# A change to a kernel

A Trainium2 kernel in raw Bass. Each change is traced through the code before it is run; then its result is given, and at the end why.

## The inputs

From the reference program:

~~~python
D_MODEL = 1024
BATCH = 1
SEQ = 1024
DEPTH = 1
CTX_LEN = 256
GRID_W = 64
MIX_WIDTH = D_MODEL
HY_WIDTH = MIX_WIDTH // 2
HG_WIDTH = MIX_WIDTH - HY_WIDTH
HG_HEADS = 4
HG_HEAD_DIM = HG_WIDTH // HG_HEADS
HY_ORDER = 2
HY_SHORT = 3
HY_BANDS = 16
HY_POS_DIM = 2 * HY_BANDS + 1
HY_FILTER_HIDDEN = 64
HY_DECAY_TARGET = 1e-2
HY_FAST_DECAY = 0.3
HY_SLOW_DECAY = 1.5
HY_WINDOW_SHIFT = 0.05
CHUNK = 64
N_EXPERTS = 16
CAPACITY_FACTOR = 2
EXPERT_FF = 2 * D_MODEL
IN_COLS = 3 * HY_WIDTH + 5 * HG_WIDTH
EPS = 1e-6
DEPTH_2 = 2
MIX_W = D_MODEL
FOURIER_W = MIX_W // 4
FOURIER_GROUPS = 4
FOURIER_GD = FOURIER_W // FOURIER_GROUPS
POOL_W = MIX_W // 4
POOL_WINDOWS = (2, 4, 8, 16)
POOL_GD = POOL_W // len(POOL_WINDOWS)
ATTN_W = MIX_W - FOURIER_W - POOL_W
QK_DIM = 64
V_DIM = 2 * QK_DIM
N_HEADS = ATTN_W // V_DIM
QK_W = N_HEADS * 2 * QK_DIM
Q_BLOCK = 128
ROPE_THETA = 10000.0
A_OFF = 0
B_OFF = A_OFF + FOURIER_W
Q_OFF = B_OFF + POOL_W
K_OFF = Q_OFF + QK_W
def setup_inputs(seed=0):
    out = dict(first_inputs(seed))
    for name, value in second_inputs(seed + 1).items():
        if name != "x":
            out[name + "_2"] = value
    return out
def setup_inputs(seed=0):
    import zlib
    import numpy as np
    out = dict(_drawn_inputs(seed))
    spreads = {}
    factors = {'ctx': 8.0,
     'c_ctx': 8.0,
     'hy_conv_b': 5.138,
     'hy_pos_b1': 3.801,
     'hy_freq1': 8.0,
     'hy_pos_b2': 3.218,
     'hy_freq2': 8.0,
     'hy_norm_g': 5.101,
     'hg_lb': 5.534,
     'hg_norm_g': 7.145,
     'norm2_g': 4.88,
     'ctx_2': 2.706,
     'norm_g_2': 4.217,
     'qk_norm_g_2': 8.0,
     'lam_vecs_2': 8.0,
     'subln_g_2': 7.177}
    for name, (base, spread) in spreads.items():
        noise = np.random.default_rng([zlib.crc32(name.encode()), seed]).standard_normal(out[name].shape)
        drawn = base * np.exp(spread * noise) if base else spread * noise
        out[name] = jnp.asarray(drawn.astype(out[name].dtype))
    for name, factor in factors.items():
        out[name] = (out[name] * factor).astype(out[name].dtype)
    return out
~~~

## The kernel

This version passes the check below. Parts that the changes do not touch are left out, as marked.

~~~python
import math
from contextlib import ExitStack, contextmanager
import concourse.bass as bass
import numpy as np
from concourse import mybir
F32 = mybir.dt.float32
F32R = mybir.dt.float32r
BF16 = mybir.dt.bfloat16
U32 = mybir.dt.uint32
ALU = mybir.AluOpType
ACT = mybir.ActivationFunctionType
AX = mybir.AxisListType.X
P = 128
D = 1024
# ... lines 15 to 18 left out
NC_ = CTX // P
TOK = SEQ + CTX
BANK = 512
GRID = 64
EPS = 1e-6
HY = 512
HG_HEADS = 4
# ... lines 26 to 38 left out
QK = 64
class Chain:
    def __init__(self, sem):
        self.sem, self.n = sem, 0
# ... lines 43 to 48 left out
        self.sem, self.base = sem, 0
    def at(self, k):
        return self.base + 16 * k
    def close(self, k):
        self.base += 16 * k
class Core:
    def __init__(self, nc, io, tap):
        self.nc, self.io, self.tap = nc, io, tap
# ... lines 57 to 61 left out
        self.load = [Lane(self.sem(f"load_done_{i}")) for i in range(12)]
# ... lines 63 to 72 left out
    def keep(self, name, shape, dt=F32):
        return self.stack.enter_context(self.nc.sbuf_tensor(name, shape, dt))
class Stage:
    def __init__(self, core, name):
        self.core, self.nc, self.name = core, core.nc, name
# ... lines 78 to 82 left out
    def sb(self, name, shape, dt=F32):
        return self.stack.enter_context(self.nc.sbuf_tensor(f"{self.name}_{name}", shape, dt))
# ... lines 85 to 88 left out
        core = self.core
# ... lines 90 to 93 left out
    def dma_sem(self, name):
        return self.core.sem(f"{self.name}_{name}")
    @contextmanager
    def block(self):
        core = self.core
        mine, core.used_sems = core.used_sems, []
# ... lines 100 to 114 left out
        self.high, self.low = st.sb(name + "_high", shape, F32R), st.sb(name + "_low", shape, F32R)
# ... lines 116 to 122 left out
    at, n = {}, 0
    for name, k in vec:
        at[name] = n
        n += k
    return at, n
AT_A, N_A = offsets(VEC_A)
# ... lines 129 to 134 left out
    nc, io = core.nc, core.io
# ... lines 136 to 142 left out
        silu_all, silu = core.silu, Parts(st, "silu", [P, 32])
        raw = [st.sb(f"raw{i}", [P, KD, BANK]) for i in range(RING)]
# ... lines 145 to 148 left out
        bias = st.sb("bias", [2, nc_])
# ... lines 150 to 152 left out
        high, low = st.sem("high"), st.sem("low")
# ... lines 154 to 267 left out
class Vectors:
    FIRST, STEPS, SLOTS, DONE = 10, 4, 4, 6
    COLS, ROWS = (6, 7, 8, 9), (4, 5, 10, 11)
    def __init__(self, core, st, whole, x, junk):
        self.core, self.nc = core, core.nc
        self.jobs = [("col", g) for g in self.COLS] + [("row", g) for g in self.ROWS] + [("late", i) for i in range(LATE_EARLY)]
        self.N, self.NC, self.NR = len(self.jobs), len(self.COLS), len(self.ROWS)
        self.raw = [st.sb(f"vec{i}", [P, KD // 2, BANK]) for i in range(self.SLOTS)]
# ... lines 276 to 278 left out
        self.bias = [x[1 + r // 2][0:2, r % 2 * BANK:(r % 2 + 1) * BANK] for r in range(4)]
# ... lines 280 to 290 left out
        j, half = divmod(h, 2)
# ... lines 292 to 296 left out
        src = (late_weights(self.core, g, k, k + KD // 2) if kind == "late" else
               self.core.io["ada_w"][0, k * P:(k + KD // 2) * P, g * BANK:(g + 1) * BANK].rearrange("(k p) n -> p k n", p=P))
        pool.dma_start(self.raw[h % self.SLOTS][:, :, :], src).then_inc(self.loaded[h % self.SLOTS], 16)
    def load_biases(self, sp):
        for to, g in self.bias_of:
# ... lines 302 to 349 left out
        core, c0 = self.core, 4 * self.COLS[0]
# ... lines 351 to 385 left out
    def close(self):
        for r in range(2):
            self.kept[r].close((self.N - self.NC) // 2)
class NextRows:
    STEPS, SLOTS, FINISH = 4, 4, 5
    def __init__(self, core, st, x, whole, spent, banks):
        self.core, self.nc = core, core.nc
        self.N = len(LATE) - LATE_MID
        self.raw = [t.rearrange("p (k n) -> p k n", n=BANK) for t in x]
# ... lines 395 to 438 left out
        to, a = self.bank[j % 2][0:2, :], self.acc[j % 2]
# ... lines 440 to 457 left out
        self.core, self.nc = core, core.nc
# ... lines 459 to 463 left out
        io = self.core.io
# ... lines 465 to 487 left out
        for part in (TWO_PI_HI, TWO_PI_LO):
# ... lines 489 to 493 left out
    def keep(self, sp):
        sp.wait_ge(self.sines, 2)
        sp.dma_start(self.core.hy_wave, self.wave).then_inc(self.kept, 16)
# ... lines 497 to 499 left out
        self.core, self.nc = core, core.nc
        self.raw = [st.sb(f"raw{i}", [P, KD, BANK]) for i in range(self.RING)]
# ... lines 502 to 531 left out
    def close(self):
        for r in range(self.RING):
            self.lane[r].close(len(range(r, self.N - LATE_EARLY, self.RING)))
        for r in range(self.ROWS):
            self.kept[r].close(len(range(r, self.N - LATE_EARLY, self.ROWS)))
def stage_front(core, name, segs, order, groups, rope=None, space=None, late=None, given=None, follow=False, mod=None,
                ahead=None, filter_inputs=None, vectors=False):
    nc, io = core.nc, core.io
    tiles = [None] * (NT + NC_)
    for src, sc, sh, t0 in segs:
# ... lines 542 to 563 left out
    RX, RS, NB, KP = 4, 6, 4, 4
# ... lines 565 to 581 left out
                junk = st.sb("junk", [P, D])[:, :]
# ... lines 583 to 586 left out
        ss, rms, rstd = st.sb("ss", [P, n]), st.sb("rms", [P, n]), st.sb("rstd", [P, n])
        bank = st.banks(8)
        (rms_done, xn_done, turned, out_a, out_v, split, done, copied_a, copied_v, high, low, w_free) = (
            st.sem(k) for k in ("rms", "xn", "turned", "out_a", "out_v", "split", "product", "copied_a", "copied_v",
                                "high", "low", "w_free"))
# ... lines 592 to 650 left out
                def load_w(g, p):
                    if g:
                        sp.wait_ge(low, KD * (g - 1) + 2 * p + 2)
                    load_front_weights(core, sp, raw, groups[g][0], p)
# ... lines 655 to 762 left out
                def keep(t):
                    pool.wait_ge(rescaled, t - FIRST + 1)
                    pool.dma_start(core.x2[(t - FIRST) * P:(t - FIRST + 1) * P, :], x2[t % 2]).then_inc(core.store[t % 2].sem, 16)
# ... lines 766 to 1114 left out
        self.raw = [rest[:, i * SEQ:(i + 1) * SEQ] for i in range(HY_RAW)]
# ... lines 1116 to 1125 left out
    raw, lane = hyena_raw(core, i)
# ... lines 1127 to 1129 left out
    nc, raw = core.nc, hyena_raw(core, i)[0]
# ... lines 1131 to 1136 left out
    half = SEQ // 2
    add, sub = core.hyena_start.fold[n % 2]
# ... lines 1139 to 1143 left out
def stage_filter(core, name="filter"):
    nc, io = core.nc, core.io
    HF = NT // 2
    RS = 6
    with Stage(core, name) as st:
# ... lines 1149 to 1153 left out
        w_high, w_low = (st.sb(k, [P, 2, 2, HY], F32R) for k in ("w_high", "w_low"))
# ... lines 1155 to 1167 left out
        core.hyena_start = start = HyenaStart(core)
# ... lines 1169 to 1171 left out
        with st.block() as block:
# ... lines 1173 to 1272 left out
            def _(dve):
# ... lines 1274 to 1311 left out
                def scale(i):
# ... lines 1313 to 1363 left out
class HgrnHead:
    def __init__(self, region):
        TL = NT + NC_
        at = [0]
# ... lines 1368 to 1374 left out
        self.x_flat = take(2 * TL * P)
# ... lines 1376 to 1387 left out
def stage_hyena(core, name="hyena"):
    nc, io = core.nc, core.io
# ... lines 1390 to 1393 left out
    with Stage(core, name) as st:
# ... lines 1395 to 1399 left out
        at = [0]
# ... lines 1401 to 1407 left out
        head = core.hgrn_head = HgrnHead(forward)
# ... lines 1409 to 1444 left out
        with st.block() as block:
            @block.sync
            def _(sp):
# ... lines 1448 to 1450 left out
                for i in range(HY_EARLY + 1, 3 * CH):
                    if i in tables:
                        src, dst, loaded = tables[i]
# ... lines 1454 to 1505 left out
            def _(act):
# ... lines 1507 to 1514 left out
                def head_forward_logs(act):
                    act.wait_ge(hg_f, 2)
                    nc.scalar.activation(head.gates[:, :, :], head.f[0], ACT.Ln).then_inc(hg_log_f, 1)
                    for d in range(2):
                        nc.scalar.activation(head.kx[d], head.kh[d], ACT.Ln,
                                             scale=core.lb[:, 1, d * 4:d * 4 + 1]).then_inc(hg_log_k, 1)
# ... lines 1521 to 1553 left out
                def side_term(i, r):
                    w0, b0 = AT_A["hy_conv_w"], AT_A["hy_conv_b"]
                    if r == 0:
# ... lines 1557 to 1560 left out
                        nc.scalar.activation(mix[i], hyena_raw(core, i)[0], ACT.Identity,
                                             scale=core.col_a[:, w0 + 12 + i:w0 + 12 + i + 1], bias=core.col_a[:, b0 + i:b0 + i + 1])
# ... lines 1563 to 1565 left out
                    last = nc.scalar.activation(sides(i)[r - 1], raw, ACT.Copy,
                                                scale=core.col_a[:, w0 + 12 * j + i:w0 + 12 * j + i + 1])
# ... lines 1568 to 1579 left out
                def square(c):
                    act.wait_ge(y_done, c + 1)
                    core.act(act, nc.scalar.activation(mix[CH + c][:, :], mix[2 * CH + c][:, :], ACT.Square))
                    nc.scalar.activation(mix[c][:, :], mix[2 * CH + c][:, :], ACT.Copy,
                                         scale=core.col_a[:, AT_A["hy_norm_g"] + c:AT_A["hy_norm_g"] + c + 1]
# ... lines 1585 to 1636 left out
            def _(pe):
# ... lines 1638 to 1652 left out
                def forward(n, c0, c1):
# ... lines 1654 to 1662 left out
                    for half, to in ((1, odd), (0, even)):
                        more = half == 0 and s == 0
# ... lines 1665 to 1744 left out
            def _(dve):
# ... lines 1746 to 1759 left out
                def part(n):
# ... lines 1761 to 1912 left out
def stage_hgrn(core, name="hgrn"):
    nc, io = core.nc, core.io
    H, TL = HG_HEADS, NT + NC_
    ORDER = [[NT + c for c in range(NC_)] + list(range(NT)), [NT + c for c in reversed(range(NC_))] + list(reversed(range(NT)))]
    STEPS = TL - 1
    SB = 4
    NSB = -(-2 * STEPS // SB)
    RIDERS = {(0, 1): (None, 0), (1, 0): (0, 1), (1, 1): (1, 2), (2, 0): (2, 3), (2, 1): (3, 4), (3, 0): (4, None)}
# ... lines 1921 to 1926 stand in the diff
        S = [[st.sb(f"s{d}{i}", [P, NT, P]) for d in range(2)] for i in range(2)]
        R = [st.sb("r0", [P, NP, UT, P])]
        head = core.hgrn_head
        st.sb("head", [P, 8 * SEQ + 16 * HY])
        sides = lambda ap: ap.rearrange("p (d t c) -> p d t c", d=2, c=P)
        z, gates, carry = head.z, head.gates, head.carry
        X, KX = sides(head.x_flat), sides(head.kx_flat)
        k1, ksum, kh, whole1, last1 = head.k1, [head.ksum], head.kh, head.whole1, head.last1
        q_ = [head.q.rearrange("p (t c) -> p t c", c=P)]
        s0, ob = head.rest[:, 0:P], [head.rest[:, (1 + i) * P:(2 + i) * P] for i in range(2)]
        dec = [head.dec, [st.sb(f"dec{d}", [P, TL])[:, :] for d in range(2)]]
        ksum.append(st.sb("ksum1", [P, NT, P])[:, :, :])
        q_.append(st.sb("q1", [P, NT, P])[:, :, :])
        R.append(st.sb("r1", [P, NP, UT, P]))
        qh = [[st.sb(f"qh{d}{i}", [P, NT, P]) for d in range(2)] for i in range(2)]
        kt = [st.sb(f"kt{i}", [P, SB, P]) for i in range(2)]
# ... lines 1943 to 1945 left out
        (inputs, qscaled, fdone, gdone, xdone, ddk, ek, khd, turned, kts, ds, sdone, dd, ed,
         rd, prod, maskd, odone, ocopied) = (st.sem(x) for x in (
             "inputs", "q_scaled", "f", "log_f", "x", "carry_exponent", "carry_exp",
             "carried", "turned", "kt", "ds", "state", "exponent", "exp", "level", "product", "masked", "o", "o_copied"))
        log_k = st.sem("log_k")
# ... lines 1951 to 1956 stand in the diff
        def halves(tile, side, l, u):
# ... lines 1958 to 1973 left out
        with st.block() as block:
            @block.sync
            def _(sp):
# ... lines 1977 to 1992 left out
                load_z(1)
# ... lines 1994 to 1999 stand in the diff
                        sp.dma_start(core.hg_o[t * P:(t + 1) * P, h * P:(h + 1) * P], ob[n % 4][:, :]
                                     ).then_inc(core.hstore[n % 4].sem, 16)
                        if t == UT + 1 and h + 2 < H:
# ... lines 2003 to 2008 stand in the diff
            @block.scalar
            def _(act):
                def forget_gates(h, d):
                    c = d * 4 + h
                    act.wait_ge(core.load[d].sem, core.load[d].at(h))
                    act.wait_ge(turned, NSB * (h - 1) + (STEPS - 1) // SB + 1 if d == 0 else NSB * h)
                    core.act(act, nc.scalar.activation(kh[d][:, :, :], z[d][:, :].rearrange("p (t c) -> p t c", c=P),
                                                       ACT.Sigmoid, scale=-1.0))
                    core.act(act, nc.scalar.activation(z[d][:, :], z[d][:, :], ACT.Sigmoid))
                    nc.scalar.activation(z[d][:, :], z[d][:, :], ACT.Identity, bias=core.lb[:, 0, c:c + 1],
                                         scale=core.lb[:, 1, c:c + 1]).then_inc(fdone, 1)
                def queries(h):
                    act.wait_ge(core.load[2 + h % 2].sem, core.load[2 + h % 2].at((h + 1) // 2))
                    core.act(act, nc.scalar.activation(q_[h % 2][:, :, :], q_[h % 2][:, :, :], ACT.Silu))
                    nc.scalar.activation(q_[h % 2][:, :, :], q_[h % 2][:, :, :], ACT.Copy, scale=float(P) ** -0.5).then_inc(qscaled, 1)
                def forward_logs(h):
# ... lines 2025 to 2028 left out
                    for d in range(2):
                        nc.scalar.activation(KX[:, d, :, :], kh[d][:, :, :], ACT.Ln,
                                             scale=core.lb[:, 1, d * 4 + h:d * 4 + h + 1]).then_inc(log_k, 1)
# ... lines 2032 to 2054 left out
                def kt_copy(h, k):
                    n = h * NSB + k
                    m = len(batch(k))
                    act.wait_ge(turned, n + 1)
                    if n >= 2:
                        act.wait_ge(ds, n - 1)
                    nc.scalar.activation(kt[n % 2][:, 0:m, :], bank[turn_bank(n)][:, 0:m * P].rearrange("p (s k) -> p s k", k=P),
                                         ACT.Copy).then_inc(kts, 1)
                def o_copy(h, t):
                    n = h * NT + t
                    act.wait_ge(odone, n + 1)
# ... lines 2066 to 2071 stand in the diff
                kt_copy(0, 0)
                for j in range(6, 10):
# ... lines 2074 to 2077 left out
                for k in range(2, NSB):
# ... lines 2079 to 2081 left out
                for h in range(H):
                    u, more = 2 * h, h + 1 < H
# ... lines 2084 to 2106 left out
                    if more:
# ... lines 2108 to 2114 left out
                    if more:
                        kt_copy(h + 1, 3)
# ... lines 2117 to 2123 stand in the diff
            @block.tensor
            def _(pe):
                def turn(h, k):
                    n = h * NSB + k
                    if h:
                        pe.wait_ge(khd, 2 * h + batch(k)[-1] // STEPS + 1)
                    if n >= 2:
                        pe.wait_ge(kts, n - 1 if n < NSB else n)
                    for j, s in enumerate(batch(k)):
# ... lines 2133 to 2136 left out
                def state(h, k):
# ... lines 2138 to 2146 left out
                    last.then_inc(ds, 1)
# ... lines 2148 to 2196 left out
            def _(dve):
# ... lines 2198 to 2206 left out
                def sums(h, d):
# ... lines 2208 to 2220 left out
                    dve.wait_ge(turned, NSB * (h - 1) + (STEPS - 1) // SB + 1 if d == 0 else NSB * h)
# ... lines 2222 to 2248 left out
                def carry_state(h, k):
                    n = h * NSB + k
                    dve.wait_ge(ds, n + 1)
# ... lines 2252 to 2283 left out
                for h in range(H):
                    u, more = 2 * h, h + 1 < H
# ... lines 2286 to 2356 left out
        for j in range(4):
            core.hstore[j].close(H * NT // 4)
def stage_mix_norm(core, raw, yo, hT, logits, name="mixout"):
    nc, io = core.nc, core.io
    H = HG_HEADS
    WP = 4
    RY, RX = 3, 4
    with Stage(core, name) as st:
        o_ = [st.sb(f"o{i}", [P, H, P])[:, :, :] for i in range(2)]
        g_ = [st.sb(f"g{i}", [P, BANK])[:, :] for i in range(2)]
        o, g = [core.out_first[0]] + [o_[t % 2] for t in range(1, NT)], [core.out_first[1]] + [g_[t % 2] for t in range(1, NT)]
        og = [st.sb(f"og{i}", [P, H, P]) for i in range(2)]
        ss, rms = st.sb("ss", [P, NT, H]), st.sb("rms", [P, NT, H])
        xss, xrms = st.sb("xss", [P, NT]), st.sb("xrms", [P, NT])
        yT = hT
# ... lines 2372 to 2378 stand in the diff
        rw = st.sb("rw", [P, KD, E])
        bank = st.banks(7)
        routing, routed, hyena_rest = st.sem("routing"), st.sem("routed"), st.sem("hyena_rest")
        hyena, gain, rooted, silu, gated, turned, placed, done, added, w_high, w_low, y_high, y_low = (
            st.sem(k) for k in ("hyena", "gain", "rooted", "silu", "gated", "turned", "placed", "product", "added",
                                "w_high", "w_low", "y_high", "y_low"))
        xrooted, xnormed, xturned, out_a, out_v = (st.sem(k) for k in ("x_rooted", "x_normed", "x_turned", "out_a", "out_v"))
        sc, sh = core.sc[2], core.mod1[:, 24:32, 0]
        with st.block() as block:
            @block.sync
            def _(sp):
# ... lines 2390 to 2396 left out
                def residual(t):
                    if t >= RX:
                        sp.wait_ge(xturned, 2 * (t - RX) + 2)
                        sp.wait_ge(core.store[4 + t % RX].sem, core.store[4 + t % RX].at(t // RX))
# ... lines 2401 to 2421 stand in the diff
                with nc.allow_non_contiguous_dma(reason="64-byte rows"):
                    sp.dma_start(rw[:, :, :], io["router_w"][0].rearrange("(k p) e -> p k e", p=P)).then_inc(routing, 16)
# ... lines 2424 to 2426 left out
                    residual(t)
# ... lines 2428 to 2434 stand in the diff
                    act.wait_ge(core.load[t % 2].sem, core.load[t % 2].at(t // 2 + 1))
# ... lines 2436 to 2444 stand in the diff
                    nc.scalar.activation(g[t], g[t], ACT.Silu).then_inc(silu, 1)
                def place(t):
                    act.wait_ge(turned, t + 1)
                    nc.scalar.activation(yT[:, 4:8, t * P:(t + 1) * P],
# ... lines 2449 to 2454 stand in the diff
                    nc.scalar.activation(y[t % RY].high[:, :, :], yT[:, :, t * P:(t + 1) * P], ACT.Copy).then_inc(y_high, 1)
                def measure(t):
                    act.wait_ge(added, 2 * t + 2)
                    core.act(act, nc.scalar.activation(junk, x1[t % RX], ACT.Square, accum_out=xss[:, t:t + 1]))
                    nc.scalar.activation(xrms[:, t:t + 1], xss[:, t:t + 1], ACT.Sqrt, bias=core.eps[:, 0:1],
                                         scale=1.0 / D).then_inc(xrooted, 1)
                def modulate(t):
                    act.wait_ge(xturned, 2 * t + 1)
                    for k in range(4):
# ... lines 2464 to 2472 stand in the diff
                        place(0)
                    if p == 1:
                        head(1)
                for t in range(NT + 2):
# ... lines 2477 to 2482 left out
                    if t + 2 < NT:
                        head(t + 2)
            @block.tensor
            def _(pe):
# ... lines 2487 to 2513 left out
                turn(0)
# ... lines 2515 to 2521 stand in the diff
                            pe.wait_ge(added, n - 1)
# ... lines 2523 to 2528 stand in the diff
                        last.then_inc(done, 1)
# ... lines 2530 to 2539 left out
            @block.vector
# ... lines 2541 to 2553 stand in the diff
                    dve.wait_ge(core.load[4 + t % RX].sem, core.load[4 + t % RX].at(t // RX + 1))
                    if t >= RX:
                        dve.wait_ge(core.store[t % RX].sem, core.store[t % RX].at(t // RX))
                    for half in range(2):
                        n = 2 * t + half
                        c = slice(half * BANK, (half + 1) * BANK)
# ... lines 2560 to 2579 left out
                for p in range(WP):
                    dve.wait_ge(w_high, p + 1)
                    raw_, hi, lo = w_piece(p)
                    nc.vector.tensor_tensor(lo, raw_, hi.bitcast(F32), ALU.subtract).then_inc(w_low, 1)
# ... lines 2584 to 2593 left out
                    if t < NT:
                        results(t)
# ... lines 2596 to 2602 stand in the diff
                for t in range(NT + 1):
                    if t + 1 < NT:
                        low(t + 1)
# ... lines 2606 to 2611 left out
                for j in range(2 * RX):
                    pool.wait_ge(core.store[j].sem, core.store[j].at(NT // RX))
# ... lines 2614 to 2620 stand in the diff
            core.store[j].close(NT // RX)
FG = FF // BANK
UNITS = 3 * FG
def load_piece(core, sp, raw, n):
    e, i = divmod(n, UNITS)
    if i < 2 * FG:
        side, r = divmod(i, 4)
        which, part = divmod(r, 2)
        w = core.io["exp_w3" if which else "exp_w1"][0][e]
        src = w[part * BANK:(part + 1) * BANK, side * D:(side + 1) * D]
    else:
        q = i - 2 * FG
        src = core.io["exp_w2"][0][e][q * BANK:(q + 1) * BANK, :]
    sp.dma_start(raw[n % len(raw)][:, :].rearrange("p (k n) -> p k n", n=D), src.rearrange("(k p) n -> p k n", p=P)
                 ).then_inc(core.load[n % len(raw)].sem, 16)
def stage_router(core, scores, raw, late, first, name="router"):
    nc, io = core.nc, core.io
    ROUNDS, HT, RH = CAP // 8, NT // 2, 4
    with Stage(core, name) as st:
# ... lines 2640 to 2660 left out
        with st.block() as block:
# ... lines 2662 to 2740 left out
            def _(act):
# ... lines 2742 to 2746 left out
                for s in range(2):
                    x, hi, _ = first.half(raw, s)
                    nc.scalar.activation(hi, x, ACT.Copy).then_inc(first.high, 1)
# ... lines 2750 to 2756 left out
            def _(dve):
# ... lines 2758 to 2792 left out
                nc.vector.tensor_tensor(lo, x, hi.bitcast(F32), ALU.subtract).then_inc(first.low, 1)
# ... lines 2794 to 2817 left out
def stage_moe(core, raw, yo, first, late, follow, name="moe"):
    nc, io = core.nc, core.io
    RW, RP = len(raw), 3
    with Stage(core, name) as st:
# ... lines 2822 to 2826 left out
        high, low = first.high, first.low
# ... lines 2828 to 2832 left out
        core.last_scatter = last_scatter
        (gain, w_used, xplaced, silu, hidden, hturn, hhigh, hplaced, yout) = (
            st.sem(k) for k in ("gain", "w_used", "x_placed", "silu", "hidden",
# ... lines 2836 to 2839 left out
        with st.block() as block:
# ... lines 2841 to 2882 left out
            def _(pe):
# ... lines 2884 to 2893 left out
                def up_piece(e, i):
                    side, r = divmod(i, 4)
                    which, part = divmod(r, 2)
# ... lines 2897 to 3046 left out
        for dst, src in zip(core.head_parts, (core.q_parts, core.k_high, core.k_low)):
            sp.dma_start(dst[:, m, :].bitcast(F32), src[m, :, :]).then_inc(core.load[2 + m].sem, 16)
    sp.dma_start(core.head_v[:, :, :], core.v_tok[:, 0:P].rearrange("(t p) c -> p t c", p=P)).then_inc(core.load[0].sem, 16)
def stage_attend(core, l, tiles_q, y_att, ahead, name):
    nc, io = core.nc, core.io
    TL = NT + NC_
    items = [(h, t, 0 if t < NT else NT, TL) for h in range(HEADS2) for t in tiles_q]
    N = len(items)
    LAG, PAIR = 3, 2
# ... lines 3056 to 3068 left out
    with Stage(core, name) as st:
# ... lines 3070 to 3083 left out
        with st.block() as block:
# ... lines 3085 to 3107 left out
            def _(pe):
# ... lines 3109 to 3135 left out
                def values(i, s):
# ... lines 3137 to 3139 left out
                    g, part = r // PAIR, 2 * (r % PAIR) + s
# ... lines 3141 to 3163 left out
            def _(act):
                def exps(i, m):
# ... lines 3166 to 3169 left out
                    nc.scalar.activation(p[i % (LAG + 1)][m][:, 0:n], scores[m][:, 0:n], ACT.Exp,
                                         bias=nb[:, i, m:m + 1], accum_out=sums[:, i, m:m + 1]).then_inc(exped, 1)
# ... lines 3172 to 3247 left out
def load_out_weights(core, sp, l, raw, p):
    half, part = divmod(p, 2)
    sp.dma_start(raw[p % 2][:, :, :], core.io["w_out_2"][l][part * BANK:(part + 1) * BANK, half * BANK:(half + 1) * BANK].rearrange(
        "(k p) n -> p k n", p=P)).then_inc(core.load[3 + p % 2].sem, 16)
def stage_mix2(core, l, segs, a, tab, y_att, y_mix, raw, name):
    nc, io = core.nc, core.io
    TL = sum(n for _, n in segs)
# ... lines 3255 to 3257 left out
    with Stage(core, name) as st:
# ... lines 3259 to 3271 left out
        rms = st.sb("rms", [P, HEADS2 * TL])
# ... lines 3273 to 3293 left out
        with st.block() as block:
# ... lines 3295 to 3406 left out
            def _(act):
                def open_gate(pos):
                    g = gate[pos % 3][:, :]
                    act.wait_ge(core.load[pos % 3].sem, core.load[pos % 3].at(pos // 3 + 1))
                    nc.scalar.activation(g, g, ACT.Silu).then_inc(silu, 1)
                def squares(m):
# ... lines 3413 to 3415 left out
                    nc.scalar.activation(square[m % RQ][:, 0:n], y_att[:, hd, c0:c0 + n], ACT.Square).then_inc(squared, 1)
                for m in range(RQ):
                    squares(m)
                for i, (cs, c, t0, nt) in enumerate(fjobs):
# ... lines 3420 to 3427 left out
                    nc.scalar.activation(to, bank[1 + i % 3][:, 0:n], ACT.Copy).then_inc(fcopied, 1)
# ... lines 3429 to 3431 left out
                    if i == 3:
                        act.wait_ge(summed, NM)
                        nc.scalar.activation(rms[:, :], bank[6][:, 0:HEADS2 * TL], ACT.Sqrt, bias=core.eps[:, 0:1],
                                             scale=1.0 / P).then_inc(rooted, 1)
# ... lines 3436 to 3438 left out
                        nc.scalar.activation(M[1][:, :, :], mm[:, 1, :, :], ACT.Copy, scale=-1.0).then_inc(mcopied, 1)
# ... lines 3440 to 3445 left out
            def _(dve):
# ... lines 3447 to 3449 left out
                def invert():
                    dve.wait_ge(rooted, 1)
                    nc.vector.reciprocal(rms[:, :], rms[:, :]).then_inc(inverted, 1)
                def norm(m):
                    hd, (c0, n) = m // len(cols), cols[m % len(cols)]
                    dve.wait_ge(spread, m + 1)
                    dve.wait_ge(silu, hd + 1)
# ... lines 3457 to 3461 left out
                for i, (j, t0, nt) in enumerate(seg_u):
# ... lines 3463 to 3476 left out
                    if j == 0:
                        step(take(slice(0, 64), s1, 0))
                        double(s2, s1, 2)
                        take(slice(64, 128), s2, 1).then_inc(pool_done, 1)
                    else:
# ... lines 3482 to 3485 left out
                        take(slice(64, 128), s2, 7).then_inc(pool_done, 1)
# ... lines 3487 to 3493 left out
                for i, (kind, c, c0, n) in enumerate(pjobs):
                    k = 2 * kind + c
                    dve.wait_ge(product_done, i + 1)
                    dve.wait_ge(silu, 4 + k + 1)
# ... lines 3498 to 3509 left out
def stage_out2(core, l, halves, raw, space, rows, following, name):
    nc, io = core.nc, core.io
    n_tiles = len(rows)
    WP = 4
    RY = 3
    with Stage(core, name) as st:
# ... lines 3516 to 3521 left out
        gates, done, scaled, added, w_high, w_low, y_high, y_low = (st.sem(k) for k in (
            "gates", "product", "scaled", "added", "w_high", "w_low", "y_high", "y_low"))
        with st.block() as block:
            @block.sync
            def _(sp):
                for p in range(2, WP):
                    sp.wait_ge(w_low, p - 1)
# ... lines 3529 to 3532 left out
                sp.dma_start(gate_bias[:, :], io["b_mod_2"][l, 2 * D:3 * D].partition_broadcast(P)).then_inc(gates, 16)
                for t, (src, _, _) in enumerate(rows):
                    if t >= 3:
                        sp.wait_ge(added, 2 * (t - 2))
                    sp.dma_start(x[t % 3][:, :], src).then_inc(core.load[t % 3].sem, 16)
                    if t == 3:
                        sp.wait_ge(w_low, WP)
                    following(sp, t)
            def w_piece(p):
                half, part = divmod(p, 2)
# ... lines 3543 to 3545 left out
            def _(act):
                def high(t):
                    if t >= RY:
                        act.wait_ge(done, 2 * (t - RY + 1))
                    for j in range(2):
                        nc.scalar.activation(y[t % RY].high[:, 4 * j:4 * j + 4, :], halves[j][:, :, t * P:(t + 1) * P],
                                             ACT.Copy).then_inc(y_high, 1)
                high(0)
                for p in range(WP):
                    act.wait_ge(core.load[3 + p % 2].sem, core.load[3 + p % 2].at(p // 2 + 1))
                    raw_, hi, _ = w_piece(p)
                    nc.scalar.activation(hi, raw_, ACT.Copy).then_inc(w_high, 1)
# ... lines 3558 to 3560 left out
            def _(pe):
                for n in range(2 * n_tiles):
                    t, half = divmod(n, 2)
                    pe.wait_ge(y_low, 2 * t + 2)
                    if n >= 8:
                        pe.wait_ge(scaled, n - 7)
                    for k in range(KD):
                        if n < 2 and k % 4 == 0:
                            pe.wait_ge(w_low, 2 * n + k // 4 + 1)
# ... lines 3570 to 3573 left out
            def _(dve):
                for p in range(WP):
                    dve.wait_ge(w_high, p + 1)
                    raw_, hi, lo = w_piece(p)
                    nc.vector.tensor_tensor(lo, raw_, hi.bitcast(F32), ALU.subtract).then_inc(w_low, 1)
# ... lines 3579 to 3593 left out
            def _(pool):
                def low(t):
                    for j in range(2):
                        pool.wait_ge(y_high, 2 * t + j + 1)
                        c = slice(4 * j, 4 * j + 4)
                        nc.gpsimd.tensor_tensor(y[t % RY].low[:, c, :], halves[j][:, :, t * P:(t + 1) * P],
                                                y[t % RY].high[:, c, :].bitcast(F32), ALU.subtract).then_inc(y_low, 1)
# ... lines 3601 to 3608 left out
        for j in range(2):
            core.load[3 + j].close(WP // 2)
# ... lines 3611 to 3613 left out
def build_program(nc, io, out, tap=None, upto=99):
    core = Core(nc, io, tap)
    with core.stack:
        core.ident = core.keep("ident", [P, P])
        core.col_a, core.col_b = core.keep("col_a", [P, N_A]), core.keep("col_b", [P, N_B])
        core.col_c = core.keep("col_c", [HFF, 4])
        core.lb = core.keep("lb", [P, 2, 8])
        core.mod1 = core.keep("mod1", [P, 48, 2])
        core.mod2 = [core.keep(f"mod2_{l}", [P, 24, 2]) for l in range(2)]
        core.sc = [core.keep(f"sc{i}", [P, 8]) for i in range(7)]
        core.eps, core.silu = core.keep("eps", [P, 1]), core.keep("silu", [P, 32])
        core.hy_rms, core.hy_rstd = core.keep("hy_rms", [P, NT]), core.keep("hy_rstd", [P, NT])
        core.moe_idx, core.moe_gate = core.keep("moe_idx", [P, E], U32), core.keep("moe_gate", [P, E])
        core.mod_rows = [core.dram("mod_rows1", [2, 48 * P]), core.dram("mod_rows2", [2, 24 * P]),
                         core.dram("mod_rows3", [2, 24 * P])]
        for name, f in STAGES[:upto]:
            f(core, out)
        core.shared.stack.close()
def run_first(core, out):
    io = core.io
    core.hy_wave = core.dram("hy_wave", [HFF, SEQ])
    with Stage(core, "first") as st:
        raw, x = st.sb("raw", [P, KD, BANK]), [st.sb(f"x{i}", [P, D]) for i in range(4)]
# ... lines 3637 to 3644 left out
    io = core.io
    win, (wave, w0, w1, skips) = given
    core.filter_in = win, wave, [w[:, :].rearrange("p (s c) -> p s c", s=2) for w in (w0, w1)], [
        skips[:, o * HY:(o + 1) * HY] for o in range(2)]
# ... lines 3649 to 3658 left out
    core.proj_t = core.dram("proj_t", [24 * P, TOK])
    core.vg = core.dram("vg", [TOK, 2 * BANK])
    m = core.mod1
    groups = []
    for src, dst, tiles in ((4, 0, NT + NC_), (7, 1, NT)):
# ... lines 3664 to 3666 left out
    for src, dst, ctx in ((0, 0, False), (1, 1, False), (2, 2, False), (3, 3, False), (5, 4, True), (6, 5, True)):
# ... lines 3668 to 3677 left out
    core.spectra = core.dram("spectra", [2, 2, SEQ, HY])
    stage_filter(core)
def run_hyena(core, out):
    core.mix_t = core.dram("mix_t", [D, SEQ])
    stage_hyena(core)
def run_hgrn(core, out):
    core.hg_o = core.dram("hg_o", [SEQ, HG_HEADS * P])
    stage_hgrn(core)
class FirstExpert:
    def __init__(self, core, st):
# ... lines 3688 to 3693 left out
        self.gathered, self.xturn, self.xwhole, self.high, self.low = (
            core.sem("moe_" + k) for k in ("gathered", "x_turned", "x_whole", "high", "low"))
# ... lines 3696 to 3699 left out
    core.x1 = core.dram("x1", [SEQ, D])
    core.xn2 = core.dram("xn2", [SEQ, D])
    core.scattered = core.sem("moe_scattered")
    core.shared = Stage(core, "shared")
    with Stage(core, "first_head") as sf:
        core.head_parts = [sf.sb(k, [P, 2, TOK], F32R) for k in ("q", "k_high", "k_low")]
        core.head_v = sf.sb("v", [P, NT + NC_, P])
    core.z = core.shared.sb("z", [P, ZN])
    with Stage(core, "moe_w") as sw:
        raw = [core.z[:, ZN - KD * BANK:ZN], core.z[:, 0:KD * BANK], sw.sb("raw2", [P, KD * BANK])]
# ... lines 3710 to 3737 left out
        self.raw = raw[0][:, :].rearrange("p (k n) -> p k n", n=BANK)
# ... lines 3739 to 3741 left out
        self.junk = gap
# ... lines 3743 to 3748 left out
def load_mod_rows(core, sp, l, to):
    row, bias = to
# ... lines 3751 to 3754 left out
def run_second_front(core, l, space=None, given=None, ahead=None, mod=None):
    io = core.io
    nctx = NC_ if l == 0 else 0
    if l == 0:
        core.x2 = core.dram("x2", [SEQ, D])
        core.x3, core.ctx3 = core.dram("x3", [SEQ, D]), core.dram("ctx3", [CTX, D])
        core.a_tok, core.b_t = core.dram("a_tok", [TOK, 256]), core.dram("b_t", [256, TOK])
        core.v_tok = core.dram("v_tok", [TOK, BANK])
        core.q_parts, core.k_high, core.k_low = (core.dram(k, [2 * HEADS2, P, TOK]) for k in ("q_parts", "k_high", "k_low"))
        core.gate_t = core.dram("gate_t", [D, TOK])
# ... lines 3765 to 3785 left out
def run_second(core, out, l):
    io = core.io
# ... lines 3788 to 3791 left out
        run_second_front(core, l, given=(front_raw, [core.z[:, i * D:(i + 1) * D] for i in range(4)]), ahead=tile, mod=mod)
# ... lines 3793 to 3795 left out
    TL = NT + nctx
# ... lines 3797 to 3808 left out
        raw = [front_raw[:, 4 * i:4 * i + 4, :] for i in range(2)]
# ... lines 3810 to 3853 left out
    half = SEQ // 2
    slot = np.concatenate([np.arange(0, half, 2), np.arange(1, half, 2)])[:, None]
    angle = lambda n: ((2 * k[None, :half] + 1) * n % (4 * SEQ)) * (math.pi / (2 * SEQ))
    add, sub = angle(np.where(slot == 0, half, slot)), angle(slot)
# ... lines 3858 to 3866 left out
    half = QK // 2
# ... lines 3868 to 3894 left out
    io = {k: nc.dram_tensor("in_" + k, a.shape, mybir.dt.from_np(a.dtype), kind="ExternalInput").ap()
          for k, a in arrays.items()}
# ... lines 3897 to 3900 left out
~~~

## The check

Each version is built for the chip and then run in the instruction-level simulator with its race detector on. The run must end, and the outputs must be finite and agree with the reference within bounds. A version can fail by a data race, a semaphore race, a deadlock, NaN or inf, wrong values, a read of memory that it has not written, or a refusal by the build. The simulator fills memory that was never written with NaN and refuses most reads of bytes that still belong to an earlier tile.

## Change 1, to the kernel above

~~~diff
--- before.py
+++ after.py
@@ -1921,6 +1921,7 @@
     UT = NT // 2
     NP = 2 * LEVELS
     NB = 2
+    core.head0 = core.keep("head0", [P, 2, H])
     with Stage(core, name) as st:
         v = st.sb("v", [P, TL, BANK])
         mask = st.sb("mask", [P, 4 * NB, P])
@@ -1951,6 +1952,10 @@
         dead = head.x_flat[:, 2 * P:2 * P + 2 * BANK]
         core.out_first = dead[:, 0:BANK].rearrange("p (h c) -> p h c", c=P), dead[:, BANK:2 * BANK]
         out_o, out_g = core.out_first
+        core.out_hyena = head.x_flat[:, 2 * P + 2 * BANK:2 * P + 3 * BANK].rearrange("p (k t) -> p k t", t=P)
+        core.out_w = st.sb("out_w", [P, 4, BANK])
+        core.out_early = st.dma_sem("out_early")
+        ss0, rms0 = core.head0[:, 0, :], core.head0[:, 1, :]
         def level_of(j):
             k, l = divmod(j, LEVELS)
             return 1 - k, l, P >> l + 1
@@ -1994,6 +1999,9 @@
                 for h in range(H):
                     if h + 1 < H:
                         load_q(h + 1)
+                    if h == 1:
+                        sp.dma_start(core.out_w[:, :, :], io["w_out"][0][0:BANK, 0:BANK].rearrange("(k p) n -> p k n", p=P)
+                                     ).then_inc(core.out_early, 16)
                     for t in range(NT):
                         n = h * NT + t
                         sp.wait_ge(ocopied, n + 1)
@@ -2003,6 +2011,8 @@
                             load_z(h + 2)
                         if h == H - 1 and t == UT:
                             sp.wait_ge(dd, 2 * H * NP)
+                            sp.dma_start(core.out_hyena, core.mix_t[0:HY, 0:P].rearrange("(k p) t -> p k t", p=P)
+                                         ).then_inc(core.out_early, 16)
                             sp.dma_start(out_g, core.vg[0:P, BANK:2 * BANK]).then_inc(core.load[2].sem, 16)
                             sp.wait_ge(core.hstore[0].sem, core.hstore[0].at((H - 1) * NT // 4 + 1))
                             sp.dma_start(out_o, core.hg_o[0:P, :].rearrange("p (h c) -> p h c", c=P)).then_inc(core.load[0].sem, 16)
@@ -2066,6 +2076,18 @@
                     if n >= 4:
                         act.wait_ge(core.hstore[n % 4].sem, core.hstore[n % 4].at(n // 4))
                     nc.scalar.activation(ob[n % 4][:, :], bank[3 + 2 * (n % 2)][:, 0:P], ACT.Copy).then_inc(ocopied, 1)
+                def first_squares():
+                    junk = kt[0][:, 0, :]
+                    act.wait_ge(ds, H * NSB)
+                    act.wait_ge(core.load[0].sem, core.load[0].at(H))
+                    for h in range(H):
+                        core.act(act, nc.scalar.activation(junk, out_o[:, h, :], ACT.Square, accum_out=ss0[:, h:h + 1]))
+                    core.act(act, nc.scalar.activation(core.hy_rms[:, :], core.hy_rms[:, :], ACT.Sqrt, bias=core.eps[:, 0:1],
+                                                       scale=1.0 / HY))
+                    core.act(act, nc.scalar.activation(rms0, ss0, ACT.Sqrt, bias=core.eps[:, 0:1], scale=1.0 / P))
+                def first_gate():
+                    act.wait_ge(core.load[2].sem, core.load[2].at((H - 1) // 2 + 1))
+                    core.act(act, nc.scalar.activation(out_g, out_g, ACT.Silu))
                 carried_first()
                 for j in range(6):
                     level(0, j)
@@ -2117,7 +2139,11 @@
                         kt_copy(h + 1, 4)
                     if h + 2 < H:
                         forget_gates(h + 2, 0)
+                    if not more:
+                        first_squares()
                     o_copy(h, 6)
+                    if not more:
+                        first_gate()
                     if h + 2 < H:
                         forget_gates(h + 2, 1)
                     o_copy(h, 7)
@@ -2372,7 +2398,8 @@
         y = [Parts(st, f"y{i}", [P, KD, P]) for i in range(RY)]
         w = Parts(st, "w", [P, KD, D])
         gate = st.sb("gate", [P, D])
-        w_raw = [raw[0][:, i * 2 * D:(i + 1) * 2 * D].rearrange("p (k n) -> p k n", n=BANK) for i in range(2)]
+        w_raw = [core.out_w[:, :, :]] + [raw[0][:, i * 2 * D:(i + 1) * 2 * D].rearrange("p (k n) -> p k n", n=BANK) for i in range(2)]
+        w_raw.append(w_raw[1])
         x = [raw[1][:, i * D:(i + 1) * D] for i in range(RX)]
         x1 = [raw[2][:, i * D:(i + 1) * D] for i in range(RX)]
         junk, head_junk = yo[0][:, :], yo[1][:, 0:P]
@@ -2401,21 +2428,20 @@
                     sp.dma_start(x[t % RX], io["x"][0][t * P:(t + 1) * P, :]).then_inc(core.load[4 + t % RX].sem, 16)
                 def load_w(p):
                     half, part = divmod(p, 2)
-                    if p >= 2:
-                        sp.wait_ge(w_low, p - 1)
-                    sp.dma_start(w_raw[p % 2], io["w_out"][0][part * BANK:(part + 1) * BANK, half * BANK:(half + 1) * BANK].rearrange(
+                    if p == 3:
+                        sp.wait_ge(w_low, 2)
+                    sp.dma_start(w_raw[p], io["w_out"][0][part * BANK:(part + 1) * BANK, half * BANK:(half + 1) * BANK].rearrange(
                         "(k p) n -> p k n", p=P)).then_inc(core.load[8 + p % 2].sem, 16)
                 def load_hyena(t0, t1, sem):
                     sp.dma_start(yT[:, 0:4, t0 * P:t1 * P], core.mix_t[0:HY, t0 * P:t1 * P].rearrange("(k p) t -> p k t", p=P)
                                  ).then_inc(sem, 16)
-                load_w(0)
-                load_hyena(0, 2, hyena)
                 load_w(1)
+                load_hyena(1, 2, hyena)
+                load_w(2)
                 core.stored(sp, core.hstore[0:4])
                 tile(1)
                 sp.dma_start(gate[:, :], core.mod_rows[0][0, 2 * D:3 * D].partition_broadcast(P)).then_inc(gain, 16)
                 residual(0)
-                load_w(2)
                 tile(2)
                 load_w(3)
                 load_hyena(2, NT, hyena_rest)
@@ -2428,7 +2454,7 @@
             def w_piece(p):
                 half, part = divmod(p, 2)
                 k, c = slice(4 * part, 4 * part + 4), slice(half * BANK, (half + 1) * BANK)
-                return w_raw[p % 2], w.high[:, k, c], w.low[:, k, c]
+                return w_raw[p], w.high[:, k, c], w.low[:, k, c]
             @block.scalar
             def _(act):
                 def head(t):
@@ -2436,9 +2462,6 @@
                     for h in range(H):
                         core.act(act, nc.scalar.activation(head_junk, o[t][:, h, :], ACT.Square,
                                                            accum_out=ss[:, t, h:h + 1]))
-                    if t == 0:
-                        core.act(act, nc.scalar.activation(core.hy_rms[:, :], core.hy_rms[:, :], ACT.Sqrt, bias=core.eps[:, 0:1],
-                                                           scale=1.0 / HY))
                     nc.scalar.activation(rms[:, t, :], ss[:, t, :], ACT.Sqrt, bias=core.eps[:, 0:1],
                                          scale=1.0 / P).then_inc(rooted, 1)
                     act.wait_ge(core.load[2 + t % 2].sem, core.load[2 + t % 2].at(t // 2 + 1))
@@ -2449,6 +2472,9 @@
                                          bank[0][:, :].rearrange("p (k t) -> p k t", t=P), ACT.Copy,
                                          scale=core.col_a[:, AT_A["hg_norm_g"]:AT_A["hg_norm_g"] + 1]).then_inc(placed, 1)
                     act.wait_ge(placed, t + 1)
+                    if t == 0:
+                        nc.scalar.activation(y[0].high[:, 4:8, :], yT[:, 4:8, 0:P], ACT.Copy).then_inc(y_high, 1)
+                        return
                     act.wait_ge(hyena if t < 2 else hyena_rest, 16)
                     if t >= RY:
                         act.wait_ge(done, 2 * (t - RY + 1))
@@ -2464,9 +2490,11 @@
                         last = nc.scalar.activation(hT[:, k, t * P:(t + 1) * P], bank[5][:, k * P:(k + 1) * P],
                                                     ACT.Identity, bias=sh[:, k:k + 1], scale=sc[:, k:k + 1])
                     last.then_inc(out_a, 1)
-                head(0)
+                act.wait_ge(core.out_early, 32)
+                nc.scalar.activation(y[0].high[:, 0:4, :], core.out_hyena, ACT.Copy).then_inc(y_high, 1)
                 for p in range(WP):
-                    act.wait_ge(core.load[8 + p % 2].sem, core.load[8 + p % 2].at(p // 2 + 1))
+                    if p:
+                        act.wait_ge(core.load[8 + p % 2].sem, core.load[8 + p % 2].at((p + 1) // 2))
                     raw_, hi, _ = w_piece(p)
                     nc.scalar.activation(hi, raw_, ACT.Copy).then_inc(w_high, 1)
                     if p == 0:
@@ -2515,7 +2543,7 @@
                 for t in range(NT):
                     if 1 <= t < NT - 1:
                         turn(t + 1)
-                    pe.wait_ge(y_low, t + 1)
+                    pe.wait_ge(y_low, t + 2 if t else 1)
                     for half in range(2):
                         n = 2 * t + half
                         if n >= 2:
@@ -2523,6 +2551,8 @@
                         for k in range(KD):
                             if n < 2 and k % 4 == 0:
                                 pe.wait_ge(w_low, 2 * n + k // 4 + 1)
+                            if n == 0 and k == 4:
+                                pe.wait_ge(y_low, 2)
                             part = k // 4
                             last = product(nc, bank[1 + 2 * (n % 2) + part][:, :], y[t % RY][:, k, :],
                                            w[:, k, half * BANK:(half + 1) * BANK], k % 4 == 0, k % 4 == 3)
@@ -2541,13 +2571,17 @@
             def _(dve):
                 step = lambda ins: core.dve(dve, ins)
                 def gated_output(t):
-                    dve.wait_ge(rooted, t + 1)
-                    step(nc.vector.reciprocal(rms[:, t, :], rms[:, t, :]))
+                    if t:
+                        dve.wait_ge(rooted, t)
+                        step(nc.vector.reciprocal(rms[:, t, :], rms[:, t, :]))
+                    else:
+                        step(nc.vector.reciprocal(rms[:, 0, :], core.head0[:, 1, :]))
                     if t >= 2:
                         dve.wait_ge(turned, t - 1)
                     step(nc.vector.tensor_tensor(og[t % 2][:, :, :], o[t],
                                                  rms[:, t, :].unsqueeze(2).to_broadcast([P, H, P]), ALU.mult))
-                    dve.wait_ge(silu, t + 1)
+                    if t:
+                        dve.wait_ge(silu, t)
                     nc.vector.tensor_tensor(og[t % 2][:, :, :], og[t % 2][:, :, :],
                                             g[t].rearrange("p (h c) -> p h c", c=P), ALU.mult).then_inc(gated, 1)
                 def results(t):
@@ -2596,7 +2630,14 @@
             @block.gpsimd
             def _(pool):
                 def low(t):
-                    pool.wait_ge(y_high, t + 1)
+                    if t == 0:
+                        for half, src in enumerate((core.out_hyena, yT[:, 4:8, 0:P])):
+                            c = slice(4 * half, 4 * half + 4)
+                            pool.wait_ge(y_high, half + 1)
+                            nc.gpsimd.tensor_tensor(y[0].low[:, c, :], src, y[0].high[:, c, :].bitcast(F32), ALU.subtract
+                                                    ).then_inc(y_low, 1)
+                        return
+                    pool.wait_ge(y_high, t + 2)
                     nc.gpsimd.tensor_tensor(y[t % RY].low[:, :, :], yT[:, :, t * P:(t + 1) * P],
                                             y[t % RY].high[:, :, :].bitcast(F32), ALU.subtract).then_inc(y_low, 1)
                 low(0)
@@ -2614,7 +2655,7 @@
         for j in range(2):
             core.load[j].close(NT // 2)
             core.load[2 + j].close(NT // 2)
-            core.load[8 + j].close(WP // 2)
+            core.load[8 + j].close(WP // 2 - 1 + j)
         for j in range(RX):
             core.load[4 + j].close(NT // RX)
         for j in range(2 * RX):
~~~

### Trace

**Step 1, the hunks in order.**
- `core.head0`: a kept [P, 2, H] fp32 tile, 32 bytes per partition, made before the hgrn stage opens.
- `out_hyena` views x_flat floats 1280..1791. `out_w` [P,4,512] (8 KiB) and DMA semaphore `out_early` are new.
- hgrn SP: loads `out_w` at h == 1, and `out_hyena` at h == 3, t == UT.
- hgrn ACT: `first_squares` before `o_copy(3, 6)`, `first_gate` after it. They write kt[0], hy_rms, head0 and out_g.
- mix_norm `w_raw`: four entries, with [3] = [1]. `load_w`, `load_hyena` and `w_piece` are reordered or reindexed.
- ACT: `head(0)` and its hy_rms root are removed, `place(0)` is split, and an `out_early` wait is added.
- PE, DVE and Pool: new counts for y_low, rooted, silu and y_high.
- `core.load[8 + j].close` becomes 1 + j.

**Step 2, hgrn load counts.** Does `core.load[0].at(H)` mean out_o? `forget_gates(h, 0)` waits `at(h)`, so h = 3 is at(3) and out_o is the fourth, at(4) = at(H). For load[2], `queries` waits `at((h + 1) // 2)`: h = 0 gives 0 and h = 2 gives 1. out_g is then the second, and `(H - 1) // 2 + 1` = 2. Both counts name the intended DMA.

**Step 3, can `first_squares` hang?** ACT stops before `o_copy(3, 6)`. SP issues out_o at t = 4 after `ocopied` 29, `dd` 2*H*NP and `hstore[0]` at 3*8//4+1 = 7. Store 7 of slot 0 is n = 24, that is t = 0 of head 3, issued four trips earlier. SP needs no o_copy later than t = 4 for this. The copies before t = 6 in head 3 are partly in left-out lines, but the order ends with 6 and 7. `dd` is DVE work, and all of it precedes products that the late o_copies need. `ds` H*NSB: head 3's `kt_copy` calls run as `kt_copy(h + 1, ...)` during h = 2, so ACT owes PE nothing there. No cycle shows.

**Step 4, kt[0] as junk.** PE reads kt in `state`, which ends with `last.then_inc(ds, 1)`. The wait on every ds covers those reads, and no kt copy follows. Each ACTIVATE goes through `core.act`, so the four junk writes, and the ss0 read after them, follow that serialised chain.

**Step 5, is x_flat 1280..1791 free at t == UT?** X is viewed `(d t c)` with 1280 floats per side. The old `dead` region is side 0, tiles 2 to 9; the new piece is side 1, tiles 0 to 3. It is inside the 2560 floats. X feeds the exponents, and `sp.wait_ge(dd, 2 * H * NP)` stands immediately above the DMA. That is the full count for both sides of every head, so side 1 is as finished as side 0. KX and rest are other takes. DRAM source: mix_t is written by the hyena stage. The earlier kernel read it near the start of mix_norm; the lines that wait for hyena's stores are left out, so this ordering stays a residual doubt.

**Step 6, out_early.** Two increments of 16 reach it, and its only wait is 32, so no partial count can pass. The Trainium skill's DMA page warns that intermediate values on a shared semaphore say nothing; here only the full total is used. ACT waits, then increments y_high and w_high, through which Pool and DVE inherit the order.

**Step 7, w pieces.** p = 0 reads out_w. p = 1 takes raw[0] floats 0..2047 on load[9]; p = 2 takes 2048..4095 on load[8]; p = 3 reuses p = 1's half. ACT waits `at((p + 1) // 2)`: p = 1 gives load[9] at 1, p = 2 load[8] at 1, p = 3 load[9] at 2. Closing with 1 and 2 agrees. The reuse waits `w_low` 2, and w_low 2 is DVE finishing piece 1 after w_high 2, so both readers are done.

**Step 8, y counts.** y_high is 1 for the hyena half, 2 for `place(0)`, and t + 2 for t ≥ 1. Pool's `low(0)` waits 1 and 2, then t + 2. y_low has the same numbering; PE waits 1 at t = 0, then 2 at n = 0, k = 4, then 3 at t = 1 and 9 at t = 7, which is the total. y[0] is rewritten at t = 3 under `done` 2, after both halves of t = 0. The only waits that the early return in `place(0)` skips are the hyena wait and an RY wait that t = 0 never takes.

**Step 9, yT tile 0.** `load_hyena(1, 2, hyena)` no longer fills yT[:, 0:4, 0:P]. The printed readers of tile 0 are `place(0)` and `low(0)`; the hyena half is taken from `core.out_hyena`, by ACT's copy before `place(0)` and by `low(0)`. No unwritten read appears.

**Step 10, rooted and silu.** `head(1)` is now the first increment, and DVE waits t for t ≥ 1. For t = 0, rms comes from head0[:, 1, :], written by `rms0` in hgrn, and g[0] is already through Silu. The hy_rms root also moves ahead of the stage boundary. A left-out wait on rooted 1 would still be met, only later.

**Step 11, operands.** Pool touches SBUF only; Silu, Square and Sqrt are fp32 in SBUF; the new high parts go to F32R tiles as before. Each is legal.

**Step 12, addresses.** Two accesses cross a stage's end. `out_w` and `out_hyena` are read in mix_norm, after the hgrn stage that reserved them has closed. Does a later tile cover them? `out_first` already survives in the same manner, but the allocations between are partly left out. Hgrn space: v 20480, mask 4096, S 16384, head 65536, ksum1 and q1 8192, qh 16384, kt 4096 bytes. R depends on LEVELS, which is left out, so the total cannot be formed.

The second point is `head0`. It is taken after hyena's forward region was fixed and before hgrn's tiles, so `st.sb("head", ...)` may start 32 bytes higher than before while the head views stay put. If the old start matched forward's exactly, R[0]'s last 32 bytes would fall on the head's first. Hyena's preceding sizes are left out, so the printed lines do not show such an overlap.

**Step 13, weighing.** Every printed count, reuse and engine order agrees, and no certain fault was found. The riskiest new access is the overwrite of X side 1 by `out_hyena`, closed by `sp.wait_ge(dd, 2 * H * NP)`. What stays open is placement: the 32-byte shift, and the lifetime of out_w beyond its stage. If it failed, an overlap seen as a race would be the likely form. The forecast is a pass, with moderate confidence.

Verdict before the run: it passes the check (chance of passing: 64 in 100).

### Result

The version failed with a data race.

~~~text
RaceCondition: Single-core race (core 0)
WRITE(hgrn_r0) without proper synchronization with prior op WRITE(hyena_forward) that updates load_done_0 to 160, but this WRITE only waited on load_done_0 >= 144. The prior op is SDMA packets on HWDGE queue of SP (qSPDynamicHW) engines 0,1,2,3,4,5,6,7,8,9,10,11,12,13,14,15 (#220 on engine 0).
Prior Instruction I-5969 :  SP DMACopy out=[dt.float32@hyena_forward_set:[[16384, 128], [1, 1280]]] in=[dt.float32@proj_t_set+2785280:[[1280, 128], [1, 1280]]] queue=qSPDynamicHW mode=Copy oob_is_err=True cce_op=AluOpType.bypass single_packet=False ant_dge_precooked=True  update:S[load_done_0]+=16
Current Instruction I-7549 : DVE TensorTensor out=[dt.float32@hgrn_r0_set+6656:[[7168, 128], [1, 512]]] in=[dt.float32@hyena_forward_set+3840:[[16384, 128], [2, 256], [1281, 2]], dt.float32@hyena_forward_set+7680:[[16384, 128], [2, 256], [1281, 2]]] op=AluOpType.add  update:S[stage_5_mods_w_used]++1
~~~

## Trying a fix

Step 12 found it: `head0`'s 32 bytes lift `hgrn_r0` (28672-byte rows, DVE write I-7549) onto the first bytes of `hyena_forward`, which I-5969 loads; `load_done_0` is awaited to 144, not 160. The repair needs eight kept floats without new space; `core.moe_gate` has sixteen, likely idle until routing.

~~~diff
--- before.py
+++ after.py
@@ -1922,5 +1922,5 @@
     NP = 2 * LEVELS
     NB = 2
-    core.head0 = core.keep("head0", [P, 2, H])
+    core.head0 = core.moe_gate[:, 0:2 * H].rearrange("p (k h) -> p k h", h=H)
     with Stage(core, name) as st:
         v = st.sb("v", [P, TL, BANK])
~~~

No tile is added below the hgrn stage, so `R[0]` ends where it did in the passing kernel and the head views line up again. The eight floats are written in hgrn and read once in mix_norm, before the router. A left-out earlier use of `core.moe_gate` would break this. The larger open risk is a later tile covering `out_w` or `out_hyena` after their stage closes, which the first race could have hidden. Chance of passing: 70 in 100.

The patched version failed with a data race.

~~~text
RaceCondition: Single-core race (core 0)
WRITE(h2_hT) without proper synchronization with prior op READ(hyena_forward) which is Activation instruction #560, but this WRITE is only synchronized with Activation instructions through #559.
Prior Instruction I-8303 : ACT Activation wait:S[hgrn_out_early]>=32 out=[dt.float32r@mixout_y0_high_set:[[1024, 128], [1, 512]]] in=[dt.float32@hyena_forward_set+5120:[[16384, 128], [1, 512]], 0, 1, 0] func=ActivationFunctionType.Copy  update:S[stage_15_front1_xn]++1
Current Instruction I-8306 : ACT Activation wait:S[stage_84_hyena_b_copied]>=1 out=[dt.float32@h2_hT_set+4096:[[8192, 128], [1024, 4], [1, 128]]] in=[dt.float32@mixout_bank0_set:[[512, 128], [1, 512]], 0, dt.float32@col_a_set+68:[[117, 128], [1, 1]], 0] func=ActivationFunctionType.Copy  update:S[stage_83_hyena_back]++1
~~~

### A second try, on top of the first

The first fault is gone; its race hid this one. `x_flat` starts at element 3840 of `hyena_forward`, so I-8303 reads `core.out_hyena` at 5120. I-8306 is `place(0)`, writing `yT[:, 4:8, 0:P]`, `h2_hT` element 4096 on, over those bytes. The message names ACT: synchronized through #559, the read is #560. Pool's `low(0)` reads `core.out_hyena` too, also unordered. The change's new view set this off. `y_low` 1 follows `y_high` 1, so one wait on it before `place(0)` writes covers both readers; `y_high` alone would leave Pool. The same slip was considered for `core.out_w`: if it lay under `w.low`, piece 1 would write there with no wait for DVE's read of piece 0. ACT waiting `w_low` 1 before `w_high` 2 would order that.

~~~diff
--- before.py
+++ after.py
@@ -2469,4 +2469,6 @@
                 def place(t):
                     act.wait_ge(turned, t + 1)
+                    if t == 0:
+                        act.wait_ge(y_low, 1)
                     nc.scalar.activation(yT[:, 4:8, t * P:(t + 1) * P],
                                          bank[0][:, :].rearrange("p (k t) -> p k t", t=P), ACT.Copy,
@@ -2496,4 +2498,5 @@
                     if p:
                         act.wait_ge(core.load[8 + p % 2].sem, core.load[8 + p % 2].at((p + 1) // 2))
+                        act.wait_ge(w_low, 1)
                     raw_, hi, _ = w_piece(p)
                     nc.scalar.activation(hi, raw_, ACT.Copy).then_inc(w_high, 1)
~~~

Pool's first half needs only `y_high` 1, so the `y_low` wait ends, and its later increment follows `place(0)`. `w_low` 1 needs `w_high` 1, already issued; it would deadlock only if left-out DVE lines put `gated_output(1)` before piece 0, since `head(1)` comes after ACT's piece 1. No address changes. Another reuse of the bytes of `out_w` or `out_hyena` by a left-out tile remains possible, so the odds are moderate. Chance of passing: 66 in 100.

The patched version passed the check.

The run confirms both cures together: `head0` in `core.moe_gate` removes the shift, and the `y_low` wait covers both readers of `out_hyena`; the version was not run on a chip. It gives `moe_gate` a second use, and that it is idle until routing was a guess at left-out lines. The `w_low` wait guards a guessed overlap under `w.low`, was not tested alone and may be more order than needed. "The eight floats are written in hgrn and read once in mix_norm" is false: mix_norm reads four, `core.head0[:, 1, :]`; the other four, `ss0`, are read in hgrn.

## Why change 1 failed

Views that outlive their stage are safe only where later tiles leave them alone or wait for their readers. `st.sb("head", [P, 8 * SEQ + 16 * HY])` discards its result and only reserves the region in which `core.hgrn_head`'s views lie. Before the change no keep came between the stages, so `r0`, taken just before it, ended below the views.

In mix_norm nothing reserves `out_hyena`, and `hT`, which is `yT`, covers it. Before the change `out_hyena` did not exist; the hyena half came from `yT` itself. `out_first` has DVE as its reader in mix_norm, and `place(0)` waits for that through `gated` and `turned`. The new readers, ACT's copy and Pool's `low(0)`, stood outside that chain.

A chip could be harmed too (not run): in the first fault the bytes really are shared, so even an ordered write could destroy head data. The Trainium skill's overview calls unsynchronised access to one memory a real hazard, and Pool's read beside ACT's write is one.

The trace in hindsight. Step 12 reached the first cause and let it go. It wrote that "R[0]'s last 32 bytes would fall on the head's first" if the old start matched `forward` exactly, then treated the match as unproven, and step 13 forecast a pass.

The match could be inferred from printed lines, and the messages' row of 16384 elements for `hyena_forward`, which is the size of the reservation, agrees with it. The reservation is bound to no name, while `z`, `gates`, `carry` and `X` come from `core.hgrn_head`, built on `HgrnHead(forward)`. A reservation nobody uses protects those views only if it lands on them, so tiles taken before it must keep their start relative to the views. A late keep moves it whatever the sizes before it are.

Step 12 also asked whether a later tile covers `out_w` and `out_hyena`. For `out_hyena` the second run answers yes, and the trace missed that fault. The sizes that place `hT` are left out, but the doubt called for an ordering check: nothing in `place(0)` waited for the readers of `core.out_hyena`. Neither step 9, on whether `yT` was still filled, nor step 8, on the counts, the rewrite of `y[0]` and the waits that the early return skips, asked for that order. For `out_w` no run showed a fault; the patched version still reads it after its stage closes, with one wait more.

Step 13's statement that every printed reuse agrees is therefore wrong, and so is its forecast. The access that it called riskiest, the overwrite of X side 1 in hgrn, is in neither message; the later read of those bytes is. The semaphore counts in steps 2, 3, 7 and 8 recount correctly.

To carry over. When a change adds a persistent allocation between two stages, check whether the later stage uses views made in the earlier one and protects them with an unbound reservation; a shift can then lay a neighbouring tile over those views. When a view outlives its stage, make each later write that may cover its bytes wait for all its readers.
